# Rework of the RMS statistics broadcast, the first gate/up group order, deferred down-projection staging, and the delays of the deferred norm steps

A Trainium2 kernel in Tile, reviewed for correctness before it was run.

## The reference

~~~python
import jax, jax.numpy as jnp
from jax import lax
import numpy as np
D_MODEL = 1024
BATCH = 1
SEQ = 1024
DEPTH = 2
DEC_BATCH = 8
DEC_SEQ = 1
PAST_LEN = 1024
PAGE_SIZE = 128
N_A_LAYERS = DEPTH // 2
N_B_LAYERS = DEPTH - N_A_LAYERS
CONV_WIDTH = 3
HEAD_DIM = 64
N_HEADS = D_MODEL // HEAD_DIM
N_KV_HEADS = N_HEADS // 4
GROUP = N_HEADS // N_KV_HEADS
WINDOW = 128
D_FF = -(-8 * D_MODEL // (3 * 256)) * 256
ROPE_THETA = 10000.0
EPS = 1e-6
kernel_name = "yoco_shortconv_swa_sink_decoder_step"
def rmsnorm(x, g):
    xf = x.astype(jnp.float32)
    inv = lax.rsqrt(jnp.mean(xf * xf, axis=-1, keepdims=True) + EPS)
    return (xf * inv).astype(x.dtype) * g
def rope(x, pos):
    half = HEAD_DIM // 2
    freqs = ROPE_THETA ** (-jnp.arange(half, dtype=jnp.float32) / half)
    ang = pos.astype(jnp.float32)[:, None] * freqs[None, :]
    cos = jnp.cos(ang)[:, None, :].astype(x.dtype)
    sin = jnp.sin(ang)[:, None, :].astype(x.dtype)
    x1, x2 = x[..., :half], x[..., half:]
    return jnp.concatenate([x1 * cos - x2 * sin, x2 * cos + x1 * sin], axis=-1)
def short_conv(h, prefix, w_in, conv_w, w_out):
    b, c, xv = jnp.split(h @ w_in, 3, axis=-1)
    u = c * xv
    u_ext = jnp.concatenate([prefix.astype(u.dtype), u], axis=1)
    L = h.shape[1]
    y = conv_w[0] * u_ext[:, 0:L]
    for j in range(1, CONV_WIDTH):
        y = y + conv_w[j] * u_ext[:, j:j + L]
    return (b * y) @ w_out, u_ext[:, -(CONV_WIDTH - 1):]
def swiglu(h, w_gu, w_down):
    g, u = jnp.split(h @ w_gu, 2, axis=-1)
    return (jax.nn.silu(g) * u) @ w_down
def window_attention(q, k, v, sinks, prefix_valid):
    N, Lq = q.shape[0], q.shape[1]
    Lk = k.shape[1]
    qg = q.reshape(N, Lq, N_KV_HEADS, GROUP, HEAD_DIM)
    s = jnp.einsum('nqkgd,nskd->nkgqs', qg, k).astype(jnp.float32) * (HEAD_DIM ** -0.5)
    a = jnp.arange(Lq)[:, None]
    bidx = jnp.arange(Lk)[None, :]
    band = (bidx > a) & (bidx <= a + WINDOW)
    valid = band[None] & ((bidx >= WINDOW)[None] | prefix_valid[:, None, None])
    s = jnp.where(valid[:, None, None], s, -jnp.inf)
    sink = sinks.astype(jnp.float32).reshape(1, N_KV_HEADS, GROUP, 1, 1)
    m = jnp.maximum(jnp.max(s, axis=-1, keepdims=True), sink)
    p = jnp.exp(s - m)
    denom = jnp.sum(p, axis=-1, keepdims=True) + jnp.exp(sink - m)
    o = jnp.einsum('nkgqs,nskd->nqkgd', (p / denom).astype(v.dtype), v)
    return o.reshape(N, Lq, N_HEADS * HEAD_DIM)
def trunk(x, pos, conv_prefix, k_prefix, v_prefix,
          norm_a, w_in_a, conv_w, w_out_a,
          norm_kv, w_kv,
          norm_b, w_q, w_o, sinks,
          norm_ffn, w_gu, w_down, norm_final):
    N, L = x.shape[0], x.shape[1]
    conv_states = []
    for l in range(N_A_LAYERS):
        out, st = short_conv(rmsnorm(x, norm_a[l]), conv_prefix[l], w_in_a[l], conv_w[l], w_out_a[l])
        x = x + out
        x = x + swiglu(rmsnorm(x, norm_ffn[l]), w_gu[l], w_down[l])
        conv_states.append(st)
    conv_states = jnp.stack(conv_states, axis=0)
    k, v = jnp.split(rmsnorm(x, norm_kv) @ w_kv, 2, axis=-1)
    k = rope(k.reshape(N, L, N_KV_HEADS, HEAD_DIM), pos)
    v = v.reshape(N, L, N_KV_HEADS, HEAD_DIM)
    if k_prefix is None:
        nblk = L // WINDOW
        zpad = jnp.zeros((N, WINDOW, N_KV_HEADS, HEAD_DIM), k.dtype)
        def band_keys(t):
            prev = jnp.concatenate([zpad, t[:, :-WINDOW]], axis=1).reshape(N * nblk, WINDOW, N_KV_HEADS, HEAD_DIM)
            cur = t.reshape(N * nblk, WINDOW, N_KV_HEADS, HEAD_DIM)
            return jnp.concatenate([prev, cur], axis=1)
        kb, vb = band_keys(k), band_keys(v)
        prefix_valid = jnp.tile(jnp.arange(nblk) > 0, N)
        k_win, v_win = k[:, -WINDOW:], v[:, -WINDOW:]
    else:
        kb = jnp.concatenate([k_prefix.astype(k.dtype), k], axis=1)
        vb = jnp.concatenate([v_prefix.astype(v.dtype), v], axis=1)
        prefix_valid = jnp.ones((N,), dtype=bool)
        k_win, v_win = kb[:, -WINDOW:], vb[:, -WINDOW:]
    for l in range(N_B_LAYERS):
        h = rmsnorm(x, norm_b[l])
        q = rope((h @ w_q[l]).reshape(N, L, N_HEADS, HEAD_DIM), pos)
        if k_prefix is None:
            qb = q.reshape(N * (L // WINDOW), WINDOW, N_HEADS, HEAD_DIM)
            o = window_attention(qb, kb, vb, sinks[l], prefix_valid).reshape(N, L, N_HEADS * HEAD_DIM)
        else:
            o = window_attention(q, kb, vb, sinks[l], prefix_valid)
        x = x + o @ w_o[l]
        li = N_A_LAYERS + l
        x = x + swiglu(rmsnorm(x, norm_ffn[li]), w_gu[li], w_down[li])
    return rmsnorm(x, norm_final), conv_states, k_win, v_win
def setup_inputs(seed: int = 0) -> dict:
    key = jax.random.key(seed)
    ks = jax.random.split(key, 24)
    f32 = jnp.float32
    D = D_MODEL
    def nrm(k, shape, scale):
        return jax.random.normal(k, shape, f32) * scale
    def gain(k, shape):
        return 1.0 + 0.05 * jax.random.normal(k, shape, f32)
    return {
        "x_prompt": nrm(ks[0], (BATCH, SEQ, D), 1.0),
        "x_sample": nrm(ks[1], (DEC_BATCH, DEC_SEQ, D), 1.0),
        "cache_conv": nrm(ks[2], (N_A_LAYERS, DEC_BATCH, CONV_WIDTH - 1, D), 1.0),
        "cache_k": nrm(ks[3], (DEC_BATCH, WINDOW, N_KV_HEADS, HEAD_DIM), 1.0),
        "cache_v": nrm(ks[4], (DEC_BATCH, WINDOW, N_KV_HEADS, HEAD_DIM), 1.0),
        "norm_a": gain(ks[5], (N_A_LAYERS, D)),
        "w_in_a": nrm(ks[6], (N_A_LAYERS, D, 3 * D), D ** -0.5),
        "conv_w": nrm(ks[7], (N_A_LAYERS, CONV_WIDTH, D), CONV_WIDTH ** -0.5),
        "w_out_a": nrm(ks[8], (N_A_LAYERS, D, D), D ** -0.5),
        "norm_kv": gain(ks[9], (D,)),
        "w_kv": nrm(ks[10], (D, 2 * N_KV_HEADS * HEAD_DIM), D ** -0.5),
        "norm_b": gain(ks[11], (N_B_LAYERS, D)),
        "w_q": nrm(ks[12], (N_B_LAYERS, D, N_HEADS * HEAD_DIM), D ** -0.5),
        "w_o": nrm(ks[13], (N_B_LAYERS, N_HEADS * HEAD_DIM, D), (N_HEADS * HEAD_DIM) ** -0.5),
        "sinks": nrm(ks[14], (N_B_LAYERS, N_HEADS), 0.5),
        "norm_ffn": gain(ks[15], (DEPTH, D)),
        "w_gu": nrm(ks[16], (DEPTH, D, 2 * D_FF), D ** -0.5),
        "w_down": nrm(ks[17], (DEPTH, D_FF, D), D_FF ** -0.5),
        "norm_final": gain(ks[18], (D,)),
    }
def reference(x_prompt, x_sample, cache_conv, cache_k, cache_v,
              norm_a, w_in_a, conv_w, w_out_a, norm_kv, w_kv,
              norm_b, w_q, w_o, sinks, norm_ffn, w_gu, w_down, norm_final):
    B, L = x_prompt.shape[0], x_prompt.shape[1]
    S = x_sample.shape[1]
    pos_prompt = jnp.arange(L, dtype=jnp.int32)
    pos_sample = PAST_LEN + jnp.arange(S, dtype=jnp.int32)
    conv_zero = jnp.zeros((N_A_LAYERS, B, CONV_WIDTH - 1, D_MODEL), x_prompt.dtype)
    y_prompt, conv_prompt, k_win_prompt, v_win_prompt = trunk(
        x_prompt, pos_prompt, conv_zero, None, None,
        norm_a, w_in_a, conv_w, w_out_a, norm_kv, w_kv,
        norm_b, w_q, w_o, sinks, norm_ffn, w_gu, w_down, norm_final)
    y_sample, conv_sample, k_win_sample, v_win_sample = trunk(
        x_sample, pos_sample, cache_conv, cache_k, cache_v,
        norm_a, w_in_a, conv_w, w_out_a, norm_kv, w_kv,
        norm_b, w_q, w_o, sinks, norm_ffn, w_gu, w_down, norm_final)
    return (y_prompt, y_sample, conv_prompt, k_win_prompt, v_win_prompt, conv_sample, k_win_sample, v_win_sample)
_drawn_inputs = setup_inputs
def setup_inputs(seed=0):
    import zlib
    import numpy as np
    out = dict(_drawn_inputs(seed))
    spreads = {}
    factors = {'norm_b': 8.0, 'sinks': 30.143}
    for name, (base, spread) in spreads.items():
        noise = np.random.default_rng([zlib.crc32(name.encode()), seed]).standard_normal(out[name].shape)
        drawn = base * np.exp(spread * noise) if base else spread * noise
        out[name] = __import__('jax').numpy.asarray(drawn.astype(out[name].dtype))
    for name, factor in factors.items():
        out[name] = (out[name] * factor).astype(out[name].dtype)
    return out
~~~

## The kernel before

This version passed the check below.

Parts that the change does not touch are left out, as marked.

~~~python
from contextlib import ExitStack
from functools import partial
import numpy as np
import concourse.bass as bass
import concourse.tile as tile
from concourse import mybir
from concourse._compat import with_exitstack
F32 = mybir.dt.float32
F32R = mybir.dt.float32r
I32 = mybir.dt.int32
AF = mybir.ActivationFunctionType
ALU = mybir.AluOpType
AX = mybir.AxisListType
P = 128
D = 1024
NC = D // P
SEQ = 1024
NS = 8
T = SEQ + NS
DFF = 2816
NJ = DFF // P
W = 128
NKV = 4
HD = 64
EPS = 1e-6
MAGIC = 1597463007.0
NEG = -3.0e38
TT = [(0, 384), (384, 768), (768, T)]
TH = T // 2
TS = TH // 2
FT = [(i * TS, (i + 1) * TS) for i in range(4)]
NP = NJ // 2
CONV_ROUNDS = [(0, 4), (4, 8)]
SP = 8
SEVEN = (1, 5, 6, 3, 7, 2, 4)
HID = [c for m in range(SP, NP) for c in (m, m + NP)]
FFN_ROUNDS = [(0, 2), (2, 6)]
S_GAIN = 0
S_CONVW = 48
S_SINK = 72
S_SROW = 88
S_NEG = 89
S_N = 90
C_ID, C_ONE, C_MU, C_MC, C_MP = range(5)
@with_exitstack
def trunk_kernel(ctx, tc, A):
    nc = tc.nc
    V, S, G, PE, Q = nc.vector, nc.scalar, nc.gpsimd, nc.tensor, nc.sync
    const = ctx.enter_context(tc.tile_pool(name="const", bufs=1))
    nt = ctx.enter_context(tc.tile_pool(name="nt", bufs=2))
    wp = ctx.enter_context(tc.tile_pool(name="wp", bufs=3))
    dr = ctx.enter_context(tc.tile_pool(name="dr", bufs=1, space=bass.MemoryType.DRAM))
    xd = dr.tile([P, NC, T], F32, name="xd")
    hd = dr.tile([NJ - 2 * SP, P, 2, T], F32, name="hd")
    sd = dr.tile([SP, 7, P, T], F32, name="sd")
    x = const.tile([P, NC, T], F32, name="x")
    Hh = const.tile([P, NC, T], F32R, name="Hh")
    Hl = const.tile([P, NC, T], F32R, name="Hl")
    cst = const.tile([P, 5, P], F32, name="cst")
    sm = const.tile([P, S_N], F32, name="sm")
    inv = const.tile([P, T], F32, name="inv")
    inv_tok = const.tile([P, len(TT), 4], F32, name="inv_tok")
# ... lines 63 to 69 left out
    def fetch(src, n):
        raw = wp.tile([P, 1024], F32, name="wraw", bufs=3)
        Q.dma_start(raw[:, :n], src)
        return raw
    def load_w(src, n, lo=V, rows=None, raw=None, parts=1):
        raw = fetch(src, n) if raw is None else raw
        wh = wp.tile([P, 1024], F32R, name="wh", bufs=4)
        wl = wp.tile([P, 1024], F32R, name="wl", bufs=4)
        if rows is not None:
            gi, k0, nk = rows
            g = sm[:, S_GAIN + gi * NC + k0 : S_GAIN + gi * NC + k0 + nk]
            r3 = raw[:, :n].rearrange("p (k c) -> p k c", k=nk)
            G.tensor_tensor(
                r3, r3, g[:, :, None].broadcast_to([P, nk, n // nk]), op=ALU.mult
            )
        for i in range(parts):
            c = slice(i * n // parts, (i + 1) * n // parts)
            S.activation(wh[:, c], raw[:, c], AF.Copy)
            lo.tensor_tensor(wl[:, c], raw[:, c], wh[:, c].bitcast(F32), op=ALU.subtract)
        return wh, wl
    pools = []
    def mm_tile():
        pool, pairs = pools[-1]
        if pairs:
            return pool.tile([P, 2, 512], F32, name="mm2")[:, 0]
        return pool.tile([P, 512], F32, name="mm")
    pending = []
    def later(groups, fn):
        if groups:
            pending.append([groups, fn])
        else:
            fn()
    def tick():
        for p in pending:
            p[0] -= 1
        while pending and pending[0][0] <= 0:
            pending.pop(0)[1]()
    def mm3(out, wh, wl, col0, xs, part=None):
        n = len(xs)
        for i in range(n) if part is None else part:
            xh, xl = xs[i]
            c = slice(col0 + i * P, col0 + (i + 1) * P)
            PE.matmul(out, wh[:, c], xh, start=i == 0, stop=False)
            PE.matmul(out, wh[:, c], xl, start=False, stop=False)
            PE.matmul(out, wl[:, c], xh, start=False, stop=i == n - 1)
        if i == n - 1:
            tick()
    def h_chunks(a, b):
        return [(Hh[:, k, a:b], Hl[:, k, a:b]) for k in range(NC)]
    def split(hi, lo, src, eng=V):
        S.activation(hi, src, AF.Copy)
        eng.tensor_tensor(lo, src, hi.bitcast(F32), op=ALU.subtract)
    def new_acc():
        return nt.tile([P, 384], F32, name="acc")
    def sq_acc(acc, k, a, b, eng=None):
        w = b - a
        xc = x[:, k, a:b]
        sq = acc if k == 0 else nt.tile([P, 384], F32, name="sq")
        if eng is None:
            S.activation(sq[:, :w], xc, AF.Square)
        else:
            eng.tensor_tensor(sq[:, :w], xc, xc, op=ALU.mult)
        if k:
            G.tensor_tensor(acc[:, :w], acc[:, :w], sq[:, :w], op=ALU.add)
    def token_blocks(w):
        nb = w // P
        at = [(t * P, t * P, P) for t in range(nb)]
        if w % P:
            at.append((w - P, nb * P, w % P))
        return at
    def rms_tokens(acc, w, y):
        at = token_blocks(w)
        n = len(at)
        ps = mm_tile()
        for t, (o, _, _) in enumerate(at):
            PE.matmul(ps[:, t : t + 1], acc[:, o : o + P], ones[:, 0:1], start=True, stop=True)
        st = nt.tile([P, 3, 4], F32, name="nst", bufs=1)
        v, z = st[:, 0, :n], st[:, 1, :n]
        y = st[:, 2, :n] if y is None else y[:, :n]
        V.tensor_scalar(v, ps[:, :n], 1.0 / D, EPS, op0=ALU.mult, op1=ALU.add)
        V.tensor_scalar(
            y.bitcast(I32), v.bitcast(I32), -0.5, MAGIC, op0=ALU.mult, op1=ALU.add
        )
        for _ in range(3):
            V.tensor_tensor(z, y, y, op=ALU.mult)
            V.scalar_tensor_tensor(z, z, -0.5, v, op0=ALU.mult, op1=ALU.mult)
            V.scalar_tensor_tensor(y, z, 1.5, y, op0=ALU.add, op1=ALU.mult)
        dg = nt.tile([P, 384], F32, name="dg", bufs=1)
        for t, (_, c, m) in enumerate(at):
            V.tensor_scalar(
                dg[:, c : c + m], ident[:, P - m :], y[:, t : t + 1], None, op0=ALU.mult
            )
        return dg
    def spread(dg, w):
        ib = mm_tile()
        PE.matmul(ib[:, :w], ones, dg[:, :w], start=True, stop=True)
        return ib[:, :w]
    def stats(acc, ti, first, second, then=None):
        a, b = TT[ti]
        def one():
            dg = rms_tokens(acc, b - a, inv_tok[:, ti])
            def two():
                S.activation(inv[:, a:b], spread(dg, b - a), AF.Copy)
                if then is not None:
                    then()
            later(second - first, two)
        later(first, one)
    def prep(k, a, b, gi):
        hi, lo, xc = Hh[:, k, a:b], Hl[:, k, a:b], x[:, k, a:b]
        if gi is None:
            split(hi, lo, xc)
        else:
            S.activation(hi, xc, AF.Copy, scale=gain(gi, k))
            V.scalar_tensor_tensor(
                lo, xc, gain(gi, k), hi.bitcast(F32), op0=ALU.mult, op1=ALU.subtract
            )
    def x_add(ps, m, a, b):
        V.tensor_tensor(x[:, m, a:b], ps, x[:, m, a:b], op=ALU.add)
    k0, k1 = slice(0, 4), slice(4, 8)
    extra = {}
    owed = []
    def extra_splits(s):
        a0, b0 = FT[s]
        a1, b1 = FT[2 + s]
        for e, src in enumerate((x[:, k1, a1:b1], x[:, k0, a1:b1], x[:, k1, a0:b0])):
            split(extra["h"][:, e, :, a0:b0], extra["l"][:, e, :, a0:b0], src)
    def ffn_operands(ti):
# ... lines 197 to 199 left out
        if ti < 2:
            for k in (k0, k1):
                split(Hh[:, k, a0:b0], Hl[:, k, a0:b0], x[:, k, a0:b0])
            return
        b11, b12, b21, b22 = (x[:, k, c] for k in (k0, k1) for c in (slice(a0, b0), slice(a1, b1)))
        split(Hh[:, k1, a1:b1], Hl[:, k1, a1:b1], b22)
        V.tensor_tensor(b11, b12, b11, op=ALU.subtract)
        split(Hh[:, k0, a1:b1], Hl[:, k0, a1:b1], b11)
        G.tensor_tensor(b12, b22, b12, op=ALU.subtract)
        V.tensor_tensor(b22, b22, b11, op=ALU.subtract)
        G.tensor_tensor(b21, b21, b22, op=ALU.subtract)
        if extra:
            extra_splits(s)
        else:
            owed.append(s)
    def ffn_tile(acc, ti, gi, first, second):
        a, b = FT[ti]
        Q.dma_start(xd[:, :, a:b], x[:, :, a:b])
        def one():
            dg = rms_tokens(acc, b - a, None)
            def two():
                iv = spread(dg, b - a)
                for k in range(NC):
                    V.scalar_tensor_tensor(
                        x[:, k, a:b], x[:, k, a:b], gain(gi, k), iv, op0=ALU.mult, op1=ALU.mult
                    )
                ffn_operands(ti)
            later(second - first, two)
        later(first, one)
    def down_round(hid, w_dram, nk, gi=None, after_tile=None, tiles=TT):
        per = 8 // nk
        n = per * nk * P
        def unit(u):
            k = min(per, NC - u * per) * nk * P
            return load_w(w_dram[:, u * n : u * n + k], k)
        def part(w, m, a, b):
            ps = mm_tile()
            mm3(
                ps[:, : b - a], *w, (m % per) * nk * P,
                [(h[:, a:b], l[:, a:b]) for h, l in hid],
            )
            x_add(ps[:, : b - a], m, a, b)
        if after_tile is None:
            for m in range(NC):
                if m % per == 0:
# ... lines 245 to 248 left out
        units = [unit(u) for u in range(-(-NC // per))]
        for ti in (0, 2, 1, 3) if tiles is FT else range(len(tiles)):
            a, b = tiles[ti]
            acc = new_acc()
            for m in range(NC):
                part(units[m // per], m, a, b)
                sq_acc(acc, m, a, b)
                if gi not in ("ffn", "final"):
                    prep(m, a, b, gi)
            after_tile(acc, ti)
    def conv_mixer():
        with tc.tile_pool(name="cv", bufs=2) as cv:
            us = cv.tile([P, NC, NS], F32, name="us", bufs=1)
            upre = cv.tile([P, 2, NS], F32, name="upre", bufs=1)
            ulast = cv.tile([P, NC, 2], F32, name="ulast", bufs=1)
            inv2 = cv.tile([P, T], F32, name="inv2", bufs=1)
            raw0 = start()
            cw = lambda i, j: sm[:, S_CONVW + i * 3 + j : S_CONVW + i * 3 + j + 1]
            cc = cv.tile([P, NC, 2, NS], F32, name="cin", bufs=1)
            Q.dma_start(cc, A["cconv"])
            def gate(cv, i, ti, pcxb, ub, hh, hl):
# ... lines 270 to 276 left out
                c = cv.tile([P, 384], F32, name="cc")
                V.tensor_tensor(c[:, :w], pc[:, :w], inv2[:, a:b], op=ALU.mult)
                V.tensor_tensor(ub[:, 2 + a : 2 + pb], px[:, :pw], c[:, :pw], op=ALU.mult)
                y = cv.tile([P, 384], F32, name="cy")
                V.tensor_scalar(y[:, :pw], ub[:, a:pb], cw(i, 0), None, op0=ALU.mult)
                for j in (1, 2):
                    V.scalar_tensor_tensor(
                        y[:, :pw], ub[:, a + j : pb + j], cw(i, j), y[:, :pw],
                        op0=ALU.mult, op1=ALU.add,
                    )
                if b > SEQ:
                    for j, to in ((0, upre[:, 0]), (1, upre[:, 1])):
                        G.tensor_scalar(
                            to, cc[:, i, j], cw(i, j), 1.0, op0=ALU.mult, op1=ALU.mult
                        )
                    G.tensor_tensor(upre[:, 0], upre[:, 0], upre[:, 1], op=ALU.add)
                    V.tensor_tensor(us[:, i], px[:, pw:w], c[:, pw:w], op=ALU.mult)
                    V.scalar_tensor_tensor(
                        y[:, pw:w], us[:, i], cw(i, 2), upre[:, 0],
                        op0=ALU.mult, op1=ALU.add,
                    )
                    G.tensor_copy(ulast[:, i], ub[:, SEQ : SEQ + 2])
                G.tensor_tensor(y[:, :w], y[:, :w], inv[:, a:b], op=ALU.mult)
                V.tensor_tensor(y[:, :w], pbb[:, :w], y[:, :w], op=ALU.mult)
                split(hh[:, a:b], hl[:, a:b], y[:, :w])
            accs = []
            hid = []
            rnd = 0
            for i in range(NC):
                wu = [
                    load_w(
                        A["w_in"][:, (i * 3 + s) * 1024 : (i * 3 + s + 1) * 1024], 1024,
                        raw=raw0[s] if i == 0 else None, parts=2 if i == 0 and s < 2 else 1,
                    )
                    for s in range(3)
                ]
                ub = cv.tile([P, 2 + SEQ], F32, name="ub")
                G.memset(ub[:, 0:2], 0.0)
                hh = cv.tile([P, T], F32R, name="chh", bufs=4)
                hl = cv.tile([P, T], F32R, name="chl", bufs=4)
                for ti, (a, b) in enumerate(TT):
                    if i == 0:
                        accs.append(new_acc())
                        for k in range(NC):
                            prep(k, a, b, 0)
                        for k in range(NC):
                            sq_acc(accs[ti], k, a, b)
                    xs = h_chunks(a, b)
                    pcxb = []
                    for s in range(3):
                        ps = mm_tile()
                        pcxb.append(ps)
                        mm3(ps[:, : b - a], *wu[s], 0, xs)
                    ev = partial(gate, cv, i, ti, pcxb, ub, hh, hl)
                    if i == 0:
                        stats(accs[ti], ti, 0, 2, ev)
                    else:
                        ev()
                hid.append((hh, hl))
                r0, r1 = CONV_ROUNDS[rnd]
                if i == r1 - 1:
                    after, tiles = None, TT
                    if i == NC - 1:
                        tiles = FT
                        after = lambda acc, ti: ffn_tile(acc, ti, 1, 2, 5)
                    down_round(hid, A[f"w_out{rnd}"], r1 - r0, "ffn", after, tiles)
                    hid = []
                    rnd += 1
            Q.dma_start(A["o_cp"], ulast)
            Q.dma_start(A["o_cs"], us)
    def pair_units(w_dram, own):
        def load(n):
            w = w_dram[:, n * 2048 : (n + 1) * 2048]
            r1, r2 = fetch(w[:, 0:1024], 1024), fetch(w[:, 1024:2048], 1024)
            if own(n) is None:
                r3 = wp.tile([P, 1024], F32, name="wraw", bufs=3)
# ... lines 353 to 359 left out
            def parts(src):
                if len(out) % 2 == 0:
                    tiles.append(
                        (
                            wp.tile([P, 1024], F32R, name="wh", bufs=4),
                            wp.tile([P, 1024], F32R, name="wl", bufs=4),
                        )
                    )
                c = slice(512 * (len(out) % 2), 512 * (len(out) % 2) + 512)
                wh, wl = tiles[-1][0][:, c], tiles[-1][1][:, c]
                split(wh, wl, src)
                out.append((wh, wl))
            G.tensor_tensor(s1, a21, a22, op=ALU.add)
            parts(a11)
            G.tensor_tensor(a21, a11, a21, op=ALU.subtract)
            parts(s1)
            G.tensor_tensor(a11, s1, a11, op=ALU.subtract)
            parts(a11)
            G.tensor_tensor(s4, a12, a11, op=ALU.subtract)
            parts(s4)
            parts(a21)
            parts(a12)
            parts(a22)
            return dict(zip(SEVEN, out))
        return load
    def col(t, i):
        return t[:, i * TH : (i + 1) * TH].rearrange("p (s c) -> p s c", s=2)
    BANK = {1: 0, 6: 0, 7: 0, 4: 0, 5: 1, 3: 1, 2: 2}
    def three_banks():
        return [pools[-1][0].tile([P, 2, 512], F32, name="mm2") for _ in range(3)]
    def gate_up(layer, us):
# ... lines 391 to 403 left out
        def operand(p, k, s):
            c0, c1 = slice(*FT[s]), slice(*FT[2 + s])
            if p in (1, 2, 3, 5):
                k += 4 * (p in (2, 3))
# ... lines 408 to 410 left out
            return eh[:, e, k, c0], el[:, e, k, c0]
        def group(ps, w, p, s, first):
            wh, wl = w[p]
            for k in range(4):
                xh, xl = operand(p, k, s)
                c = slice(k * P, (k + 1) * P)
                for i, (lhs, rhs) in enumerate(((wh, xh), (wh, xl), (wl, xh))):
                    PE.matmul(
                        ps[:, s, :TS], lhs[:, c], rhs, start=first and k == 0 and i == 0,
                        stop=k == 3 and i == 2, skip_group_check=not first,
                    )
            tick()
        def put(m, src, q=None, p=None):
            nonlocal puts
            k = ring[puts % 4]
            puts += 1
            hi, lo = col(x[:, k], 0), col(x[:, k], 1)
            if src is None:
                G.tensor_tensor(lo, sg[22], sg[12], op=ALU.subtract)
                src = lo
            S.activation(hi.bitcast(F32R), src, AF.Copy)
            V.tensor_tensor(lo.bitcast(F32R), src, hi, op=ALU.subtract)
            if p is not None:
                Q.dma_start(sd[m, SEVEN.index(p)], x[:, k])
            else:
                c = slice(TH * (q % 2 == 0), TH * (q % 2 == 0) + TH)
                Q.dma_start(
                    hd[2 * (m - SP) + (q > 20), :, :, c],
                    x[:, k, :].rearrange("p (h c) -> p h c", h=2),
                )
        def finish(m, q):
            if m >= SP:
                put(m, sg[q], q=q)
            elif q == 22:
                put(m, None, p=7)
                put(m, sg[22], p=3)
            elif q == 11:
                put(m, sg[11], p=1)
                V.tensor_tensor(sg[12], sg[12], sg[11], op=ALU.subtract)
                put(m, sg[12], p=5)
                V.tensor_tensor(sg[22], sg[22], sg[12], op=ALU.subtract)
                put(m, sg[22], p=6)
            elif q == 21:
                put(m, sg[21], p=2)
                V.tensor_tensor(sg[21], sg[21], sg[22], op=ALU.subtract)
                put(m, sg[21], p=4)
        def gate_step(p, banks, s, m):
            X, Y, Z = (b[:, s, :TS] for b in banks)
            if p == 1:
                S.activation(p1[:, s], X, AF.Copy)
            elif p == 5:
                S.activation(p5[:, s], Y, AF.Copy)
            elif p == 6:
                S.activation(u2[:, s], X, AF.Copy)
            elif p == 3:
                V.tensor_tensor(sg[12][:, s], Y, u2[:, s], op=ALU.add)
                S.activation(sg[12][:, s], sg[12][:, s], AF.Silu)
            elif p == 7:
                S.activation(u3[:, s], X, AF.Copy)
                G.tensor_tensor(sg[22][:, s], u3[:, s], p5[:, s], op=ALU.add)
                S.activation(sg[22][:, s], sg[22][:, s], AF.Silu)
            elif p == 2:
                V.tensor_tensor(sg[11][:, s], Z, p1[:, s], op=ALU.add)
                S.activation(sg[11][:, s], sg[11][:, s], AF.Silu)
            else:
                S.activation(sg[21][:, s], X, AF.Silu)
        def up_step(p, banks, s, m):
            X, Y, Z = (b[:, s, :TS] for b in banks)
            up = col(x[:, ring[puts % 4]], 1)[:, s]
            if p == 1:
                S.activation(p1[:, s], X, AF.Copy)
            elif p == 5:
                S.activation(p5[:, s], Y, AF.Copy)
            elif p == 6:
                S.activation(u2[:, s], X, AF.Copy)
            elif p == 3:
                V.tensor_tensor(up, Y, u2[:, s], op=ALU.add)
                V.tensor_tensor(sg[12][:, s], up, sg[12][:, s], op=ALU.mult)
                finish(m, 12)
            elif p == 7:
                S.activation(u3[:, s], X, AF.Copy)
                G.tensor_tensor(up, u3[:, s], p5[:, s], op=ALU.add)
                G.tensor_tensor(sg[22][:, s], up, sg[22][:, s], op=ALU.mult)
                finish(m, 22)
            elif p == 2:
                V.tensor_tensor(up, Z, p1[:, s], op=ALU.add)
                V.tensor_tensor(sg[11][:, s], up, sg[11][:, s], op=ALU.mult)
                finish(m, 11)
            else:
                V.tensor_tensor(sg[21][:, s], X, sg[21][:, s], op=ALU.mult)
                finish(m, 21)
        for n in range(2 * NP):
            m, step = n // 2, up_step if n % 2 else gate_step
            w = load(n)
            banks = three_banks()
            for subs in ((0,), (1,)) if n == 0 else ((0, 1),):
                for p in (1, 2, 5, 3, 6, 7, 4) if n == 0 else SEVEN:
                    for s in subs:
                        group(banks[BANK[p]], w, p, s, p in (1, 2, 5))
                    sl = slice(subs[0], subs[-1] + 1)
                    if n or p != 3:
                        step(p, banks, sl, m)
                    if n == 0 and p == 6:
                        step(3, banks, sl, m)
    def down_weights(raw, comb):
        a21, a11, a12, a22 = (raw[:, i * 256 : (i + 1) * 256] for i in range(4))
        wh = [wp.tile([P, 1024], F32R, name="wh", bufs=4) for _ in range(2)]
        wl = [wp.tile([P, 1024], F32R, name="wl", bufs=4) for _ in range(2)]
        s5, s6, s7, s3 = (comb[:, i * 256 : (i + 1) * 256] for i in range(4))
        G.tensor_tensor(s5, a21, a22, op=ALU.add)
        G.tensor_tensor(s6, s5, a11, op=ALU.subtract)
        G.tensor_tensor(s3, a12, s6, op=ALU.subtract)
        G.tensor_tensor(s7, a11, a21, op=ALU.subtract)
        out = {}
        for t, src, ps in ((0, raw[:, 256:1024], (1, 2, 4)), (1, comb, (5, 6, 7, 3))):
            n = 128 * len(ps)
            for c in (slice(0, n), slice(n, 2 * n)):
                split(wh[t][:, c], wl[t][:, c], src[:, c])
            for i, p in enumerate(ps):
                c = slice(i * 256, (i + 1) * 256)
                out[p] = wh[t][:, c], wl[t][:, c]
        return out
    def down_seven(layer, r, slots, us, raws):
# ... lines 534 to 543 left out
        if r == 0:
            for k in (5, 1, 6, 2, 7, 3):
                Q.dma_start(x[:, k], xd[:, k])
        p1, u2 = col(inv, 0), col(inv, 1)
        for m in range(4):
            ahead(4 * r + m)
            comb = us if r or m else wp.tile([P, 1024], F32, name="wraw", bufs=3)
            w = down_weights(raws.pop(0), comb)
            banks = three_banks()
            X, Y, Z = (b[:, :, :TS] for b in banks)
            x11, x12 = col(x[:, m], 0), col(x[:, m], 1)
            x21, x22 = col(x[:, m + 4], 0), col(x[:, m + 4], 1)
            for e, p in enumerate(SEVEN):
                wh, wl = w[p]
                first = p in (1, 2, 5)
# ... lines 559 to 586 left out
    def ffn(layer, gi, after, lead=None):
        with ExitStack() as es:
            us = es.enter_context(tc.tile_pool(name=f"us{layer}", bufs=1)).tile(
                [P, 2 * TH], F32, name="u23"
            )
            with tc.tile_pool(
                name=f"pf{layer}", bufs=4, space=bass.MemoryType.PSUM, reuse_waits="tile"
            ) as psp:
                pools.append((psp, True))
                with tc.tile_pool(name=f"ff{layer}", bufs=1, reuse_waits="tile") as ff:
                    for n in "hl":
                        extra[n] = ff.tile([P, 3, 4, TH], F32R, name=f"ex{n}")
                    while owed:
                        extra_splits(owed.pop(0))
                    if lead is not None:
                        lead()
                    gate_up(layer, us)
                    extra.clear()
                fd = es.enter_context(
                    tc.tile_pool(name=f"fd{layer}", bufs=1, reuse_waits="tile")
                )
                def place(i):
                    return fd.tile([P, T], F32R, name=f"s{i}")
                own = [t[:, k] for k in range(NC) for t in (Hh, Hl)]
                raws = []
                for r in range(SP // 2):
                    slots = [place(i) for i in range(12)] + own[14:] if r % 2 else own[:14]
                    down_seven(layer, r, slots, us, raws)
                pools.pop()
            psum = ExitStack()
            psp = psum.enter_context(
                tc.tile_pool(
# ... lines 619 to 621 left out
            pools.append((psp, False))
            for r, (r0, r1) in enumerate(FFN_ROUNDS):
                last = r == len(FFN_ROUNDS) - 1
                hid = []
                for j in range(r0, r1):
                    i = 2 * (j - r0)
                    h, l = (place(i), place(i + 1)) if last else own[i : i + 2]
                    Q.dma_start(h.bitcast(F32), hd[j, :, 0])
                    Q.dma_start(l.bitcast(F32), hd[j, :, 1])
                    hid.append((h, l))
                down_round(hid, A[f"w_down{layer}_{r}"], r1 - r0, gi, after if last else None)
        return psum
    def out_projection(ti):
        a, b = FT[ti]
        w = b - a
        acc = new_acc()
        xs = h_chunks(a, b)
        for m in range(NC):
            u = load_w(A["w_o"][:, m * 1024 : (m + 1) * 1024], 1024, lo=G)
            ps = mm_tile()
            for part in (range(0, 4), range(4, 8)):
                mm3(ps[:, :w], *u, 0, xs, part)
                yield
            x_add(ps[:, :w], m, a, b)
            sq_acc(acc, m, a, b)
        ffn_tile(acc, ti, 4, 2, 4)
    def attention(psum):
        qd = dr.tile([NKV, 2, 2, 32, 4, T], F32, name="qd")
        kd = dr.tile([2, 2, 32, NKV, T], F32, name="kd")
        with tc.tile_pool(name="at", bufs=1) as at:
            k2 = at.tile([P, NKV, SEQ], F32R, name="k2")
            with tc.tile_pool(name="ro", bufs=1) as ro:
                rotary_projections(ro, qd, kd, k2)
            psum.close()
            pools.pop()
            vt = {}
            with (
                tc.tile_pool(name="psa", bufs=3, space=bass.MemoryType.PSUM) as psp,
                tc.tile_pool(name="psb", bufs=1, space=bass.MemoryType.PSUM) as ps2,
                tc.tile_pool(name="bl", bufs=1) as bl,
            ):
                pools.append((psp, False))
                rest = attend(ps2, at, bl, qd, kd, k2, vt)
                pools.pop()
        return rest
    def rotary_projections(ro, qd, kd, k2):
        rope = ro.tile([P, 2, T], F32, name="rope")
        Q.dma_start(rope, A["rope"])
        def rope_pair(wa, wb, a, b, q_scale, first=False):
            w = b - a
            xs = h_chunks(a, b)
            pa = mm_tile()
            mm3(pa[:, :w], *wa, 0, xs)
            pb = mm_tile()
            mm3(pb[:, :w], *wb, 0, xs)
            m = [ro.tile([P, 384], F32, name=f"rm{i}")[:, :w] for i in range(4)]
            if first:
                iv = inv[:, None, a:b].broadcast_to([P, 2, w])
                V.tensor_tensor(rope[:, :, a:b], rope[:, :, a:b], iv, op=ALU.mult)
            cos, sin = rope[:, 0, a:b], rope[:, 1, a:b]
            V.tensor_tensor(m[0], pa[:, :w], cos, op=ALU.mult)
            V.tensor_tensor(m[3], pa[:, :w], sin, op=ALU.mult)
            V.tensor_tensor(m[1], pb[:, :w], sin, op=ALU.mult)
            V.tensor_tensor(m[2], pb[:, :w], cos, op=ALU.mult)
            G.tensor_tensor(m[0], m[0], m[1], op=ALU.subtract)
            G.tensor_tensor(m[2], m[2], m[3], op=ALU.add)
            st = ro.tile([P, 4, 384], F32R, name="stg", bufs=2)[:, :, :w]
            for ab in range(2):
                src = m[2 * ab]
                hi, lo = st[:, ab], st[:, 2 + ab]
                if q_scale == 1.0:
                    split(hi, lo, src)
                else:
                    S.activation(hi, src, AF.Copy, scale=q_scale)
# ... lines 696 to 730 left out
    def attend(ps2, at, bl, qd, kd, k2, vt):
# ... lines 732 to 735 left out
        def value_rows(name, c0):
# ... lines 737 to 744 left out
            vt[name] = at.tile([P, 256], F32, name=f"vt{name}")
# ... lines 746 to 751 left out
        def softmax_rows(comb, n):
            st = bl.tile([P, 3, 4], F32, name="st", bufs=3)
# ... lines 754 to 766 left out
        def new_comb():
            return bl.tile([P, 4, W + 1], F32, name="comb", bufs=3)
        class Block:
            def __init__(self, g, i):
                self.g, self.i = g, i
            def load(self):
                self.q = []
                t0 = self.i * W
                for hl in range(2):
                    t = bl.tile([P, 4, W], F32R, name=f"q{hl}", bufs=3)
# ... lines 777 to 784 left out
            def scores(self):
                g, i = self.g, self.i
                sc = ps2.tile([P, 4, 256], F32, name="sc")
# ... lines 788 to 808 left out
            def turn(self):
                pt = ps2.tile([P, 4, W], F32, name="pt")
                for s in range(4):
                    PE.transpose(pt[:, s, :], self.comb[:, s, 0:W], ident)
                pc = bl.tile([P, 4, W], F32, name="pc", bufs=2)
                V.tensor_tensor(pc, pt, bc(cst[:, C_MC, :], 4), op=ALU.mult)
                self.pv = [(vt[self.i], pc)]
                if self.i:
                    pu = bl.tile([P, 4, W], F32, name="pu", bufs=2)
                    V.tensor_tensor(pu, pt, bc(cst[:, C_MP, :], 4), op=ALU.mult)
                    self.pv.append((vt[self.i - 1], pu))
            def values(self):
                g, t0 = self.g, self.i * W
                po = ps2.tile([P, 4, W], F32, name="po", bufs=2)
# ... lines 823 to 830 left out
        class Samples:
            def load(self):
                q0 = bl.tile([P, 2, 2, 8, NS], F32, name="qs")
                kn = bl.tile([P, 2, 2, NS], F32, name="kn")
# ... lines 835 to 851 left out
                for h in range(2):
                    t = wp.tile([P, 4, 2, W], F32, name="wraw", bufs=3)
# ... lines 854 to 859 left out
            def scores(self):
# ... lines 861 to 868 left out
                ss = nt.tile([P, P], F32, name="sq")
                S.activation(ss, sT[:, :P], AF.Copy)
                sc = ps2.tile([P, 4, 256], F32, name="sc")
# ... lines 872 to 876 left out
            def turn(self):
                pt = ps2.tile([P, 4, W], F32, name="pt")
                PE.transpose(pt[:, 0, :], self.comb[:, 0, 0:W], ident)
                self.pT = nt.tile([P, P], F32, name="sq")
                S.activation(self.pT, pt[:, 0, :], AF.Copy)
                self.vc = []
                for h in range(2):
                    t = wp.tile([P, 4, 256], F32, name="wraw", bufs=3)
# ... lines 885 to 889 left out
            def values(self):
                po = ps2.tile([P, 4, W], F32, name="po", bufs=2).rearrange("p a b -> p (a b)")
# ... lines 892 to 899 left out
                for g in range(NKV):
                    pr, par = g // 2, g % 2
                    r = slice(64 * par, 64 * par + 64)
                    split(
                        Hh[r, 4 * pr : 4 * pr + 4, SEQ:T], Hl[r, 4 * pr : 4 * pr + 4, SEQ:T],
# ... lines 905 to 941 left out
                fill = out_projection(ti)
                left = 16
                ti += 1
        return fill
    def start():
        a, b = TT[0]
        warm = nt.tile([P, 2, 4], F32, name="nst", bufs=1)
        G.memset(warm, 0.0)
        S.activation(warm, warm, AF.Square)
        Q.dma_start(sm, A["small"])
        raw = [wp.tile([P, 1024], F32, name="wraw", bufs=3) for _ in range(3)]
        for k in range(NC):
            Q.dma_start(x[:, k, a:b], A["xT"][:, k, a:b])
            if k in (0, 2):
                c = slice(256 * k, 256 * k + 512)
                Q.dma_start(raw[0][:, c], A["w_in"][:, c])
            if k == 5:
# ... lines 959 to 962 left out
            Q.dma_start(x[:, :, a:b], A["xT"][:, :, a:b])
        return raw
    def final(acc, ti):
        a, b = TT[ti]
        last = b == T
        def one():
            dg = rms_tokens(acc, b - a, inv_tok[:, ti])
            if last:
                while pending:
                    pending.pop(0)[1]()
            later(0 if last else 2 + ti, partial(two, dg))
        def two(dg):
            iv = spread(dg, b - a)
            S.activation(inv[:, a:b], iv, AF.Copy)
            for n in range(4):
                later(0 if last else n + ti, partial(scale, iv, 2 * n))
        def scale(iv, k0):
            for k in (k0, k0 + 1):
                y = x[:, k, a:b]
                if k in ((1, 4, 7), (), (4, 5))[ti]:
                    G.tensor_tensor(y, y, inv[:, a:b], op=ALU.mult)
                    S.activation(y, y, AF.Copy, scale=gain(5, k))
                else:
                    V.scalar_tensor_tensor(
                        y, y, gain(5, k), iv, op0=ALU.mult, op1=ALU.mult
                    )
            Q.dma_start(A["o_y"][:, k0 : k0 + 2, a:b], x[:, k0 : k0 + 2, a:b])
        later(0 if last else 2, one)
    def finish_tile(rest):
        for _ in rest:
            pass
    with tc.tile_pool(name="ps1", bufs=8, space=bass.MemoryType.PSUM) as psp:
        pools.append((psp, False))
        conv_mixer()
        pools.pop()
    psum = ffn(0, None, lambda acc, ti: stats(acc, ti, 2, 4 if ti == 2 else 8))
    rest = attention(psum)
    psum = ffn(1, "final", final, partial(finish_tile, rest))
    psum.close()
    Q.dma_start(A["o_ks"], A["cache_k"])
    Q.dma_start(A["o_vs"], A["cache_v"])
    Q.dma_start(A["o_c0"], A["cache_c"])
# ... lines 1005 to 1008 left out
def _quarters(w, pairs):
# ... lines 1010 to 1012 left out
    ]
def _pack(parts):
    return np.ascontiguousarray(np.concatenate(parts, axis=1))
def _chunk_cols(m):
    return slice(m * P, (m + 1) * P)
def _prepare(i):
    f = {k: np.asarray(v) for k, v in i.items()}
# ... lines 1020 to 1031 left out
    sk = f["sinks"][0]
    small.append(np.broadcast_to(sk, (P, 16)))
    small.append(np.tile(sk, NS).reshape(P, 1))
    small.append(np.full((P, 1), NEG, np.float32))
# ... lines 1036 to 1094 left out
_OUTS = {
# ... lines 1096 to 1106 left out
def kernel(**inputs):
# ... lines 1108 to 1111 left out
    A = {
        n: nc.dram_tensor(n, v.shape, mybir.dt.from_np(v.dtype), kind="ExternalInput").ap()
        for n, v in arrays.items()
    }
    for n, s in _OUTS.items():
        A[n] = nc.dram_tensor(n, s, F32, kind="ExternalOutput").ap()
# ... lines 1118 to 1138 left out
~~~

## The change

The change shortens the norm chain. The diagonal tile is dropped, and the per-token inverse RMS is broadcast by matmuls whose stationary operand is a zero-step view of the token column. Elementwise work moves from GPSIMD to VectorE. The first gate/up unit now starts with products 1 and 2 of both token halves, so that TensorE has work while the last tile is normalised. The Winograd combinations of a finished hidden pair are spread over the next unit's steps, and the delays of the deferred norm steps are retuned.

~~~diff
--- before.py
+++ after.py
@@ -120,31 +120,27 @@
         S.activation(hi, src, AF.Copy)
         eng.tensor_tensor(lo, src, hi.bitcast(F32), op=ALU.subtract)
     def new_acc():
         return nt.tile([P, 384], F32, name="acc")
-    def sq_acc(acc, k, a, b, eng=None):
+    def sq_acc(acc, k, a, b, eng=V):
         w = b - a
-        xc = x[:, k, a:b]
         sq = acc if k == 0 else nt.tile([P, 384], F32, name="sq")
-        if eng is None:
-            S.activation(sq[:, :w], xc, AF.Square)
-        else:
-            eng.tensor_tensor(sq[:, :w], xc, xc, op=ALU.mult)
+        S.activation(sq[:, :w], x[:, k, a:b], AF.Square)
         if k:
-            G.tensor_tensor(acc[:, :w], acc[:, :w], sq[:, :w], op=ALU.add)
+            eng.tensor_tensor(acc[:, :w], acc[:, :w], sq[:, :w], op=ALU.add)
     def token_blocks(w):
         nb = w // P
         at = [(t * P, t * P, P) for t in range(nb)]
         if w % P:
             at.append((w - P, nb * P, w % P))
         return at
-    def rms_tokens(acc, w, y):
+    def rms_tokens(acc, w, y=None):
         at = token_blocks(w)
         n = len(at)
         ps = mm_tile()
         for t, (o, _, _) in enumerate(at):
             PE.matmul(ps[:, t : t + 1], acc[:, o : o + P], ones[:, 0:1], start=True, stop=True)
-        st = nt.tile([P, 3, 4], F32, name="nst", bufs=1)
+        st = nt.tile([P, 3, 4], F32, name="nst")
         v, z = st[:, 0, :n], st[:, 1, :n]
         y = st[:, 2, :n] if y is None else y[:, :n]
         V.tensor_scalar(v, ps[:, :n], 1.0 / D, EPS, op0=ALU.mult, op1=ALU.add)
         V.tensor_scalar(
@@ -153,24 +149,23 @@
         for _ in range(3):
             V.tensor_tensor(z, y, y, op=ALU.mult)
             V.scalar_tensor_tensor(z, z, -0.5, v, op0=ALU.mult, op1=ALU.mult)
             V.scalar_tensor_tensor(y, z, 1.5, y, op0=ALU.add, op1=ALU.mult)
-        dg = nt.tile([P, 384], F32, name="dg", bufs=1)
-        for t, (_, c, m) in enumerate(at):
-            V.tensor_scalar(
-                dg[:, c : c + m], ident[:, P - m :], y[:, t : t + 1], None, op0=ALU.mult
+        return y
+    def spread(y, w):
+        ib = mm_tile()
+        for t, (_, c, m) in enumerate(token_blocks(w)):
+            PE.matmul(
+                ib[:, c : c + m], y[:, t : t + 1].broadcast_to([P, P]), ident[:, P - m :],
+                start=True, stop=True,
             )
-        return dg
-    def spread(dg, w):
-        ib = mm_tile()
-        PE.matmul(ib[:, :w], ones, dg[:, :w], start=True, stop=True)
         return ib[:, :w]
     def stats(acc, ti, first, second, then=None):
         a, b = TT[ti]
         def one():
-            dg = rms_tokens(acc, b - a, inv_tok[:, ti])
+            y = rms_tokens(acc, b - a, inv_tok[:, ti])
             def two():
-                S.activation(inv[:, a:b], spread(dg, b - a), AF.Copy)
+                S.activation(inv[:, a:b], spread(y, b - a), AF.Copy)
                 if then is not None:
                     then()
             later(second - first, two)
         later(first, one)
@@ -204,22 +199,22 @@
         b11, b12, b21, b22 = (x[:, k, c] for k in (k0, k1) for c in (slice(a0, b0), slice(a1, b1)))
         split(Hh[:, k1, a1:b1], Hl[:, k1, a1:b1], b22)
         V.tensor_tensor(b11, b12, b11, op=ALU.subtract)
         split(Hh[:, k0, a1:b1], Hl[:, k0, a1:b1], b11)
-        G.tensor_tensor(b12, b22, b12, op=ALU.subtract)
+        V.tensor_tensor(b12, b22, b12, op=ALU.subtract)
         V.tensor_tensor(b22, b22, b11, op=ALU.subtract)
-        G.tensor_tensor(b21, b21, b22, op=ALU.subtract)
+        V.tensor_tensor(b21, b21, b22, op=ALU.subtract)
         if extra:
             extra_splits(s)
         else:
             owed.append(s)
     def ffn_tile(acc, ti, gi, first, second):
         a, b = FT[ti]
         Q.dma_start(xd[:, :, a:b], x[:, :, a:b])
         def one():
-            dg = rms_tokens(acc, b - a, None)
+            y = rms_tokens(acc, b - a)
             def two():
-                iv = spread(dg, b - a)
+                iv = spread(y, b - a)
                 for k in range(NC):
                     V.scalar_tensor_tensor(
                         x[:, k, a:b], x[:, k, a:b], gain(gi, k), iv, op0=ALU.mult, op1=ALU.mult
                     )
@@ -319,9 +314,9 @@
                         accs.append(new_acc())
                         for k in range(NC):
                             prep(k, a, b, 0)
                         for k in range(NC):
-                            sq_acc(accs[ti], k, a, b)
+                            sq_acc(accs[ti], k, a, b, G)
                     xs = h_chunks(a, b)
                     pcxb = []
                     for s in range(3):
                         ps = mm_tile()
@@ -337,9 +332,9 @@
                 if i == r1 - 1:
                     after, tiles = None, TT
                     if i == NC - 1:
                         tiles = FT
-                        after = lambda acc, ti: ffn_tile(acc, ti, 1, 2, 5)
+                        after = lambda acc, ti: ffn_tile(acc, ti, 1, 3, 6)
                     down_round(hid, A[f"w_out{rnd}"], r1 - r0, "ffn", after, tiles)
                     hid = []
                     rnd += 1
             Q.dma_start(A["o_cp"], ulast)
@@ -446,15 +441,21 @@
                 put(m, sg[22], p=3)
             elif q == 11:
                 put(m, sg[11], p=1)
                 V.tensor_tensor(sg[12], sg[12], sg[11], op=ALU.subtract)
-                put(m, sg[12], p=5)
-                V.tensor_tensor(sg[22], sg[22], sg[12], op=ALU.subtract)
-                put(m, sg[22], p=6)
             elif q == 21:
-                put(m, sg[21], p=2)
-                V.tensor_tensor(sg[21], sg[21], sg[22], op=ALU.subtract)
-                put(m, sg[21], p=4)
+                after_step.update(
+                    {
+                        5: partial(less, m, 5, 12, 22),
+                        6: partial(put, m, sg[22], p=6),
+                        3: partial(less, m, 2, 21, 21),
+                        7: partial(put, m, sg[21], p=4),
+                    }
+                )
+        after_step = {}
+        def less(m, p, i, j):
+            put(m, sg[i], p=p)
+            V.tensor_tensor(sg[j], sg[j], sg[12 if j == 22 else 22], op=ALU.subtract)
         def gate_step(p, banks, s, m):
             X, Y, Z = (b[:, s, :TS] for b in banks)
             if p == 1:
                 S.activation(p1[:, s], X, AF.Copy)
@@ -502,17 +503,19 @@
         for n in range(2 * NP):
             m, step = n // 2, up_step if n % 2 else gate_step
             w = load(n)
             banks = three_banks()
-            for subs in ((0,), (1,)) if n == 0 else ((0, 1),):
-                for p in (1, 2, 5, 3, 6, 7, 4) if n == 0 else SEVEN:
-                    for s in subs:
-                        group(banks[BANK[p]], w, p, s, p in (1, 2, 5))
-                    sl = slice(subs[0], subs[-1] + 1)
-                    if n or p != 3:
-                        step(p, banks, sl, m)
-                    if n == 0 and p == 6:
-                        step(3, banks, sl, m)
+            if n:
+                order = [(p, (0, 1)) for p in SEVEN]
+            else:
+                order = [(p, (s,)) for s in (0, 1) for p in (1, 2)]
+                order += [(p, (s,)) for s in (0, 1) for p in (5, 6, 3, 7, 4)]
+            for p, subs in order:
+                for s in subs:
+                    group(banks[BANK[p]], w, p, s, p in (1, 2, 5))
+                step(p, banks, slice(subs[0], subs[-1] + 1), m)
+                if p in after_step:
+                    after_step.pop(p)()
     def down_weights(raw, comb):
         a21, a11, a12, a22 = (raw[:, i * 256 : (i + 1) * 256] for i in range(4))
         wh = [wp.tile([P, 1024], F32R, name="wh", bufs=4) for _ in range(2)]
         wl = [wp.tile([P, 1024], F32R, name="wl", bufs=4) for _ in range(2)]
@@ -636,16 +639,16 @@
         w = b - a
         acc = new_acc()
         xs = h_chunks(a, b)
         for m in range(NC):
-            u = load_w(A["w_o"][:, m * 1024 : (m + 1) * 1024], 1024, lo=G)
+            u = load_w(A["w_o"][:, m * 1024 : (m + 1) * 1024], 1024, parts=2)
             ps = mm_tile()
             for part in (range(0, 4), range(4, 8)):
                 mm3(ps[:, :w], *u, 0, xs, part)
                 yield
             x_add(ps[:, :w], m, a, b)
             sq_acc(acc, m, a, b)
-        ffn_tile(acc, ti, 4, 2, 4)
+        ffn_tile(acc, ti, 4, 3, 5)
     def attention(psum):
         qd = dr.tile([NKV, 2, 2, 32, 4, T], F32, name="qd")
         kd = dr.tile([2, 2, 32, NKV, T], F32, name="kd")
         with tc.tile_pool(name="at", bufs=1) as at:
@@ -944,9 +947,9 @@
                 ti += 1
         return fill
     def start():
         a, b = TT[0]
-        warm = nt.tile([P, 2, 4], F32, name="nst", bufs=1)
+        warm = nt.tile([P, 2, 4], F32, name="nst")
         G.memset(warm, 0.0)
         S.activation(warm, warm, AF.Square)
         Q.dma_start(sm, A["small"])
         raw = [wp.tile([P, 1024], F32, name="wraw", bufs=3) for _ in range(3)]
@@ -965,15 +968,15 @@
     def final(acc, ti):
         a, b = TT[ti]
         last = b == T
         def one():
-            dg = rms_tokens(acc, b - a, inv_tok[:, ti])
+            y = rms_tokens(acc, b - a)
             if last:
                 while pending:
                     pending.pop(0)[1]()
-            later(0 if last else 2 + ti, partial(two, dg))
-        def two(dg):
-            iv = spread(dg, b - a)
+            later(0 if last else 3, partial(two, y))
+        def two(y):
+            iv = spread(y, b - a)
             S.activation(inv[:, a:b], iv, AF.Copy)
             for n in range(4):
                 later(0 if last else n + ti, partial(scale, iv, 2 * n))
         def scale(iv, k0):
@@ -986,17 +989,17 @@
                     V.scalar_tensor_tensor(
                         y, y, gain(5, k), iv, op0=ALU.mult, op1=ALU.mult
                     )
             Q.dma_start(A["o_y"][:, k0 : k0 + 2, a:b], x[:, k0 : k0 + 2, a:b])
-        later(0 if last else 2, one)
+        later(0 if last else 3, one)
     def finish_tile(rest):
         for _ in rest:
             pass
     with tc.tile_pool(name="ps1", bufs=8, space=bass.MemoryType.PSUM) as psp:
         pools.append((psp, False))
         conv_mixer()
         pools.pop()
-    psum = ffn(0, None, lambda acc, ti: stats(acc, ti, 2, 4 if ti == 2 else 8))
+    psum = ffn(0, None, lambda acc, ti: stats(acc, ti, 3, 6))
     rest = attention(psum)
     psum = ffn(1, "final", final, partial(finish_tile, rest))
     psum.close()
     Q.dma_start(A["o_ks"], A["cache_k"])
~~~

## The check

The check is the build for the chip, then a run in the instruction-level simulator with its race detector on. The run must end, and the outputs must be finite and agree with the reference within bounds. The ways it can end:

A. it passes
B. a data race: two accesses to the same memory (SBUF, PSUM or DRAM) that nothing orders, a PSUM bank conflict among them
C. a semaphore race: a wait that different increments can meet, or an increment or clear that is not ordered with a wait and can change what the wait sees
D. deadlock or hang: instructions wait on each other for ever, whether the build finds the cycle, the simulator stops, or the run times out
E. NaN or inf turns up in an output or on the way
F. wrong values: finite, but they differ from the reference by more than the check allows
G. a read of memory that was never written or still holds another tile's data, or an access out of bounds
H. the build refuses the kernel: no space, an operand or instruction that the hardware rules do not allow, or a check of the builder such as low-precision accumulation
I. the chip stops the program with an error

## The review, before the run

**Broadcast by matmul.** `spread` computes `out[i,j] = y[P-m+j]`. For w = 258 the last block is `(130, 256, 2)`, so `ident[:, 126:]` picks tokens 256 and 257, which is right. For w = 264 the tail of 8 also matches. Every matmul is a closed group (`start=True, stop=True`) on its own columns. Clearing the written bits of the bank therefore loses nothing, as the PSUM page of the Trainium skill says only bits are cleared, not data. The zero-step stationary view is a small build risk.

**Lifetime of `y`.** `nst` now has two slots. In `ffn_tile` and `final`, `two` of one tile runs before `one` of the next, so one `y` is live at a time. `stats` keeps `y` in `inv_tok`. SBUF use falls because `dg` is gone.

**Delays.** In `final`, tile 1 runs `one` at tick 3 and `two` at tick 6, with scales at 7, 8, 9 and 10. The last tile flushes the remaining two. For `stats(acc, 2, 3, 6)`, `two` falls on tick 6. If the first rope pair visits tiles 0, 1, 2, that is inside the second `mm3` of tile 2, just before `inv` is read. This is tight but sound for that order; the loop itself is not shown.

**Deferred puts.** `after_step` is filled at q = 21 and drained in the next gate unit.
- `sg[12]` is put and subtracted after step 5, before step 3 overwrites it.
- `sg[22]` is put after step 6 and read by `less` after step 3, before step 7 overwrites it.
- `sg[21]` is put after step 7, before step 4 overwrites it.
- The last pair with m < SP is m = 7, drained at n = 16, so nothing is lost.

**PSUM slots.** Three `mm2` tiles plus one for `rms_tokens` fill the four slots. `spread` takes the slot that the statistics tile frees after its first VectorE read. There is no cycle.

**First gate unit.** This is the place that deserves the least trust. The new order is (1,s0), (2,s0), (1,s1), (2,s1), (5,s0), (6,s0), and so on. The operands are fine: by the Winograd layout, products 1 and 2 of s = 1 need only `Hh/Hl[:, :, FT[1]]`, written by tile 1's `ffn_operands`.

The outputs are the problem. Each `group` ticks once. The last tile is `ffn_tile(..., 3, 6)` in layer 0 and `(..., 3, 5)` in layer 1, so its `two` is emitted at tick 6 or 5. `gate_step(2, s=1)` is emitted after tick 4 and writes `sg[11][:, 1]`.

Where `sg` lives is hidden, so the space has to be counted in bytes per partition:
- `x`, `Hh`, `Hl`: 99072
- extra tiles: 49536
- `wp`: 45056
- `us`: 4128
- `inv`: 4128
- constants: about 3000
- `nt` before the change: about 7700

The total is about 212.6 kB, against the about 208 KiB that the SBUF page gives as usable. There is no room for a separate 8 kB `sg`. `us` is named `u23` and `inv` has room for `p1` and `p5`, so `sg` must be in two chunks of `x`.

`col(x[:, k], i)[:, 1]` is exactly the columns of `FT[1]` or `FT[3]`. `two` of tile 3 then scales `x[:, k, FT[3]]`. `ffn_operands(3)` reads `b11, b12, b21, b22` from both column ranges of all chunks and rewrites them in place.

So a Silu result replaces a chunk of normalised activations before the operands are formed. The in-place updates then spoil `sg[11][:, 1]` too. Tile orders these accesses as written, so no race is reported and the numbers stay finite.

The old order ran all of s = 0 first, so the first s = 1 step came after tick 8, well after `two`. Only a placement of both `p1` and `sg[11]` in `inv` or `us` would save the new order.

**Numerics elsewhere.** Moving adds from GPSIMD to VectorE and splitting `load_w` into two parts change no values that matter.

Chances: A 0.23, B 0.02, C 0.01, D 0.04, E 0.02, F 0.62, G 0.02, H 0.03, I 0.01.
Forecast: F

## The result

The version gave wrong values.

~~~text
output 0 (1, 1024, 1024): relative error 3.664e-01 (under 2e-2 is asked for); farthest at (0, 326, 195): -1.2136327028274536 for 1.8982560634613037
output 1 (8, 1, 1024): relative error 3.826e-01 (under 2e-2 is asked for); farthest at (2, 0, 963): 0.7009268403053284 for -1.0694080591201782
output 2 (1, 1, 2, 1024): relative error 6.393e-07 (under 2e-2 is asked for); farthest at (0, 0, 0, 230): -1.6030638217926025 for -1.6030700206756592
output 3 (1, 128, 4, 64): relative error 2.347e-01 (under 2e-2 is asked for); farthest at (0, 15, 1, 9): -2.150178909301758 for -1.10508394241333
output 4 (1, 128, 4, 64): relative error 2.341e-01 (under 2e-2 is asked for); farthest at (0, 20, 1, 34): 1.009889841079712 for -0.10274326801300049
output 5 (1, 8, 2, 1024): relative error 4.547e-07 (under 2e-2 is asked for); farthest at (0, 3, 1, 692): 4.563613414764404 for 4.563607692718506
output 6 (8, 128, 4, 64): relative error 2.049e-02 (under 2e-2 is asked for); farthest at (4, 127, 0, 46): -0.37166568636894226 for -1.1714012622833252
output 7 (8, 128, 4, 64): relative error 2.098e-02 (under 2e-2 is asked for); farthest at (1, 127, 1, 51): -1.9058949947357178 for -1.029503583908081
~~~

## The repair

A later version passed the same check. Against the failing version:

~~~diff
--- before.py
+++ after.py
@@ -506,19 +506,22 @@
             banks = three_banks()
             if n:
                 order = [(p, (0, 1)) for p in SEVEN]
             else:
                 order = [(p, (s,)) for s in (0, 1) for p in (1, 2)]
                 order += [(p, (s,)) for s in (0, 1) for p in (5, 6, 3, 7, 4)]
             for p, subs in order:
                 for s in subs:
                     group(banks[BANK[p]], w, p, s, p in (1, 2, 5))
-                step(p, banks, slice(subs[0], subs[-1] + 1), m)
+                if (n, p, s) != (0, 2, 1):
+                    step(p, banks, slice(subs[0], subs[-1] + 1), m)
+                if (n, p, s) == (0, 5, 1):
+                    step(2, banks, slice(1, 2), m)
                 if p in after_step:
                     after_step.pop(p)()
     def down_weights(raw, comb):
         a21, a11, a12, a22 = (raw[:, i * 256 : (i + 1) * 256] for i in range(4))
         wh = [wp.tile([P, 1024], F32R, name="wh", bufs=4) for _ in range(2)]
         wl = [wp.tile([P, 1024], F32R, name="wl", bufs=4) for _ in range(2)]
         s5, s6, s7, s3 = (comb[:, i * 256 : (i + 1) * 256] for i in range(4))
         G.tensor_tensor(s5, a21, a22, op=ALU.add)
         G.tensor_tensor(s6, s5, a11, op=ALU.subtract)
~~~

## Why

**The fault.** In the first gate unit the new `order` begins `(1,(0,))`, `(2,(0,))`, `(1,(1,))`, `(2,(1,))`, and calls `step` after each. The fourth entry makes `gate_step` run `V.tensor_tensor(sg[11][:, s], Z, p1[:, s], op=ALU.add)` and the Silu for s = 1. At that point the last token tile has not yet had its deferred normalisation.

**The count.** Each `group` ends in one `tick()`.
- The groups tick in this order: (1,s0) 1, (2,s0) 2, (1,s1) 3, (2,s1) 4, (5,s0) 5, (6,s0) 6.
- Layer 0 queues the last tile with `ffn_tile(acc, ti, 1, 3, 6)`. `one` runs in tick 3 and `two` in tick 6.
- Layer 1 uses `ffn_tile(acc, ti, 4, 3, 5)`, so `two` runs in tick 5.
- `sg[11][:, 1]` is written after tick 4, which is before `two` in both layers.

**Why that matters.** The lines that place `sg` are left out. The byte count in the review leaves no room for a separate `sg`, and the code already uses chunks of `x` as scratch (`up = col(x[:, ring[puts % 4]], 1)[:, s]`). If `sg[11]` is half a chunk of `x`, its s = 1 part is exactly the columns `FT[1]` or `FT[3]`.

`two` scales `x[:, k, a:b]` on `FT[3]`. `ffn_operands(3)` then reads and rewrites `b11`, `b12`, `b22` and `b21`, which cover both column ranges in all eight chunks. The Silu result therefore enters operands of remaining products (which ones depends on the chunk and half), and the rewriting spoils `sg[11][:, 1]` as well. Conflicting accesses are ordered as written, so the result is finite wrong values and no race.

The old order ran all seven products of s = 0 first. Its step 2 for s = 1 came after tick 9, against `two` at tick 5 or 4.

**The tool text fits.**
- Outputs 2 and 5 come from the convolution, before any FFN, and are right to about 6e-7.
- Outputs 3 and 4 come after the first FFN and are off by 0.23.
- The farthest prompt token, 326, lies in `FT[1]` (258 to 516). The prompt window rows shown (tokens 911 and 916) and the samples lie in `FT[3]`.
- Outputs 6 and 7 differ farthest in row 127, the only new row of 128. If the relative error is a ratio of norms, 0.235 / √128 ≈ 0.021, which is what is printed.

**The repair.** `if (n, p, s) != (0, 2, 1):` drops the early step. `if (n, p, s) == (0, 5, 1): step(2, banks, slice(1, 2), m)` runs it after tick 10, when `two` has emitted all its reads and writes of `x`. The two tests are halves of one move.

The matrix products keep their places, so the early operands of products 1 and 2 were sound. Step 1 for s = 1 also stays early, so `p1` does not lie in the endangered columns. Only the time of the write to `sg[11][:, 1]` changed and the run passed, so this cures the cause. Step 2 for s = 0 may stay early: its columns belong to `FT[0]` or `FT[2]`, whose operands are already made.

The broadcast matmuls, the `after_step` deferral, the moves to VectorE and the new delays remain in the passing version and are not at fault alone. Moving the step to another point after the (6,s0) group, still within the first unit (the next unit's step 1 overwrites `p1`), should do as well (not run).

**Not settled.** The evidence does not show which chunk and which half hold `sg[11]`, nor how much of the error comes from the operands and how much from the spoiled gate. It also does not separate layer 1's own damage from what it inherits; the count says both layers are hit.

## On a chip

Yes: the wrong order is in the program itself and its accesses are synchronised as written, so a chip would compute the same kind of wrong values without any error. This rests on the code and the printed errors; no chip run is shown.

## The review in hindsight

The forecast and the cause were right. The deciding step was setting the tick count beside the write: "`gate_step(2, s=1)` is emitted after tick 4 and writes `sg[11][:, 1]`", against `two` at tick 6 or 5. The second was counting bytes to place `sg` in `x` although its allocation is left out.

One sentence is loose: "a Silu result replaces a chunk of normalised activations". Only a 258-column quarter of a chunk is hit, and if that quarter is in `FT[3]` it is not normalised yet; `two` then scales the Silu result. The review also left open whether `p1` was endangered. The repair, which keeps step 1 for s = 1 early, shows that it was not.

## What to carry to other kernels

When work is reordered around callbacks that fire on a count, number the ticks and place every callback among the new steps, for each delay in use. Check the destinations of the moved steps as well as their operands: a scratch view of a large buffer may still hold data that a pending callback will read. Automatic ordering keeps conflicting accesses in the order in which the code is written, so a write placed too early can give wrong numbers with no race report.
